# A change to a kernel

A Trainium2 kernel in Tile. Each change is traced through the code before it is run; then its result is given, and at the end why.

## The inputs

From the reference program:

~~~python
D_MODEL = 1024
BATCH = 1
SEQ = 256
DEPTH = 2
HEAD_DIM = 64
A_HEADS = 6
B_HEADS = 5
C_HEADS = 5
MIX_WIDTH = (A_HEADS + B_HEADS + C_HEADS) * HEAD_DIM
DILATED_PATTERNS = ((128, 1), (512, 4), (2048, 16))
MLA_Q_RANK = 256
MLA_KV_RANK = 128
MLA_NOPE_DIM = 64
MLA_ROPE_DIM = 32
MLA_V_DIM = HEAD_DIM
IDX_HEADS = 8
IDX_DIM = 64
IDX_ROPE_DIM = 32
TOPK_MAX = 256
D_FF = 2816
MACARON_WEIGHT = 0.5
N_BUCKETS = 32
MAX_DISTANCE = 128
ROPE_THETA = 10000.0
QBLOCK = 128
RMS_EPS = 1e-6
N_MOD = 9
NEG_INF = -1e30
IN_SPLITS = (A_HEADS * HEAD_DIM, A_HEADS * HEAD_DIM, A_HEADS * HEAD_DIM,
             MLA_Q_RANK, MLA_KV_RANK, MLA_ROPE_DIM,
             C_HEADS * HEAD_DIM, C_HEADS * HEAD_DIM, C_HEADS * HEAD_DIM,
             IDX_HEADS * IDX_DIM, IDX_DIM, IDX_HEADS)
IN_WIDTH = sum(IN_SPLITS)
kernel_name = 'hybrid_dilated_mla_dsa_macaron_adaln'
~~~

The reference program's inputs, by name, type and shape:

~~~text
x: float32 [1, 256, 1024]
c: float32 [1, 1024]
positions: int32 [1, 256]
rel_bias: float32 [32, 11]
ada_w: float32 [2, 1024, 9216]
ada_b: float32 [2, 9216]
norm_ffn1: float32 [2, 1024]
ffn1_w_gu: float32 [2, 1024, 5632]
ffn1_w_down: float32 [2, 2816, 1024]
norm_mix: float32 [2, 1024]
w_in: float32 [2, 1024, 3112]
mla_q_norm: float32 [2, 256]
mla_w_uq: float32 [2, 256, 480]
mla_kv_norm: float32 [2, 128]
mla_w_ukv: float32 [2, 128, 640]
idx_k_norm: float32 [2, 64]
w_out: float32 [2, 1024, 1024]
norm_ffn2: float32 [2, 1024]
ffn2_w_gu: float32 [2, 1024, 5632]
ffn2_w_down: float32 [2, 2816, 1024]
final_norm: float32 [1024]
~~~

## The kernel

This version passes the check below. Parts that the changes do not touch are left out, as marked.

~~~python
from contextlib import ExitStack
import numpy as np
import concourse.bass as bass
import concourse.tile as tile
from concourse import mybir
from concourse._compat import with_exitstack
from concourse.masks import make_identity
F32 = mybir.dt.float32
F32R = mybir.dt.float32r
I32 = mybir.dt.int32
AF = mybir.ActivationFunctionType
ALU = mybir.AluOpType
PSUM = bass.MemoryType.PSUM
DRAM = bass.MemoryType.DRAM
P = 128
DEPTH = 2
D = 1024
KD = D // P
T = 256
NT = T // P
DFF = 2816
NB = DFF // 256
HD = 64
AH, BH, CH = 6, 5, 5
EPS = 1e-6
HP = 400
SKEW = 2
FIRST_WOUT = 5
HOLDS = 'pppv'
PIN_AT = 3
TURN_AT = 3
DIRECT = 2
LAG = 100
PIN_DOWN = 4
PIN_WOUT = 1
SPAN = 6
ACT_SHARE = 3
LEAD_HOLD = 4
JOB_PARTS = [10, 11, 10, 9]
LEAD = ['x', 'n', 'S0', 'C0', 'S1', 'C1', 'S2', 'C2', 'S3', 'C3', 's0', 'm0', 'a', 'C4', 'C5', 'b', 'f0', 'S4', 'S5', 'm1', 's1', 'f1']
STEPS = [['a0', 'M0', 'M1', 'q1', 'q2', 'i0', 'q4', 'q3', 'q0', 'b1', 'i2', 'b3', 'a1', 'b0', 'j0', 'i4', 'b4', 'a2', 'i6', 'v0', 'r0', 'b2', 'r1', 'v1', 'h2', 'c0', 'c1', 'j1', 'c2', 'r2', 'c3', 'h0', 'j2', 'h4', 'r3', 'r4', 'j3', 'V0', 'V1', 'r5', 'c4', 'r6', 'j4', 'r7', 'm0', 'j5', 'p2', 'j6', 'z0', 'C0', 'p0', 'w0', 'p1', 'w2', 'w1', 'j7', 'p3', 'w3', 'C4', 'p4', 'C2', 'w4'], ['M0', 'M1', 'q4', 'q2', 'q0', 'q1', 'a0', 'i0', 'i2', 'q3', 'b1', 'a1', 'b0', 'i4', 'a2', 'b4', 'i6', 'b3', 'v0', 'r0', 'j0', 'v1', 'b2', 'h0', 'r1', 'c0', 'r2', 'c1', 'h2', 'c2', 'j1', 'j2', 'j3', 'r3', 'c3', 'h4', 'j4', 'j5', 'r4', 'r5', 'r6', 'r7', 'c4', 'V0', 'V1', 'm0', 'C2', 'z0', 'p0', 'p1', 'C0', 'j6', 'p2', 'C4', 'w0', 'p3', 'w2', 'j7', 'p4', 'w3', 'w4', 'w1']]
RS = 0
SG = 1
PL = 1
TK = 1
IO = 0
EGA = 1
PTB = 4
EN = 5
CB = 6
HB = 5
SCE = 'SV'
HO = 0
RE = 0
DFS = [[1, 2, 2], [1, 2, 1]]
DWS = [[1, 1, 2], [1, 1, 1]]
TICKS = ['abcvVhC', 'abcvVhCw']
DN = 0
NEB = 3
ADA_PLAN = 'G1.SC2.SH2.SC3.SH3,G2,G3.1SC1.1SH1.1SC2,1SH2.1G1.1SC3.1SH3,1G2,1G3'
NEG = -1e30
TOPK = T // 4
IDXH = 8
QA, KA, VA, CQ, CKV, KR, QC, KC, VC, IQ, IK, IW = (
    0, 384, 768, 1152, 1408, 1536, 1568, 1888, 2208, 2528, 3040, 3104)
IN_W = 3112
G1W = 488
SH1, SC1, G1, SH2, SC2, G2, SH3, SC3, G3 = range(9)
MOD_COLS = (SH1, SC1, SH2, SC2, SH3, SC3)
NCOLS = 8 + DEPTH * 24 + DEPTH * len(MOD_COLS) * KD
ROPE_INV = [1.0, 0.5623413324356079, 0.3162277638912201, 0.17782793939113617,
            0.10000000149011612, 0.05623413249850273, 0.03162277489900589, 0.017782794311642647,
            0.009999999776482582, 0.005623413249850273, 0.003162277629598975, 0.0017782794311642647,
            0.0010000000474974513, 0.000562341301701963, 0.0003162277571391314, 0.00017782794020604342]
BUCKET_FIRST = [0, 1, 2, 3, 4, 5, 6, 7, 8, 9, 10, 11, 12, 13, 14, 15,
                16, 19, 21, 24, 27, 31, 35, 40, 46, 52, 59, 67, 77, 87, 99, 113]
def ada_unit(l, v, i):
    return ("kc", "ada_w", l, (2 * i, 2 * i + 2), [(v * D, D)])
def ada_span(l, v, k, nk, c, w):
    return ("kc", "ada_w", l, (k, k + nk), [(v * D + c, w)])
def gu_unit(name, l, b, side):
    if b == 0:
        return ("kc", name, l, (4 * side, 4 * side + 4), [(0, 256), (DFF, 256)])
    return ("ck", name, l, (0, KD), [(side * DFF + b * 256, 256)])
def dn_unit(name, l, b):
    return ("kc", name, l, (2 * b, 2 * b + 2), [(0, D)])
def win_unit(l, kind, ks, segs):
    return (kind, "w_in", l, ks, segs)
def wo_unit(l, c0, c1):
    return ("rows", "w_out", l, (c0, c1), [(0, D)])
def up_unit(l, part):
    return ("up", part, l, None, None)
def unit_len(u):
    kind, name, l, ks, segs = u
    if kind == "up":
        return 2 * 480 if name == "uq" else 640
    if kind == "rows":
        return 2 * D
    return (ks[1] - ks[0]) * sum(n for _, n in segs)
def unit_data(u, inp):
    kind, name, l, ks, segs = u
    if kind == "up" and name == "uq":
        return inp["mla_w_uq"][l].reshape(2, P, 480).transpose(1, 0, 2).reshape(P, -1)
    if kind == "up":
        return inp["mla_w_ukv"][l].reshape(P, BH, 2, HD).transpose(0, 2, 1, 3).reshape(P, -1)
    w = inp[name][l]
    if kind == "rows":
        return np.concatenate([w[c * P:(c + 1) * P] for c in ks], axis=1)
    w = w[ks[0] * P:ks[1] * P]
    w = np.concatenate([w[:, c:c + n] for c, n in segs], axis=1)
    nk = ks[1] - ks[0]
    if kind == "kc":
        return w.reshape(nk, P, -1).transpose(1, 0, 2).reshape(P, -1)
    return w.reshape(nk, P, -1, P).transpose(1, 2, 0, 3).reshape(P, -1)
def g1_units(l):
    segs = [(CQ, 384), (IK, 64), (KR, 32), (IW, 8)]
    return [win_unit(l, "kc", (0, 4), segs), win_unit(l, "kc", (4, 8), segs)]
def g2_units(l):
    return [win_unit(l, "kc", (0, 4), [(IQ, 512)]), win_unit(l, "kc", (4, 8), [(IQ, 512)])]
def c_units(l):
    return [win_unit(l, "ck", (0, 8), [(QC, 256)]), win_unit(l, "ck", (0, 8), [(QC + 256, 256)]),
            win_unit(l, "ck", (0, 8), [(QC + 512, 128)]), win_unit(l, "kc", (0, 4), [(VC, 320)]),
            win_unit(l, "kc", (4, 8), [(VC, 320)])]
def a_units(l):
    return [win_unit(l, "ck", (0, 8), [(QA + P * j, P), (KA + P * j, P)]) for j in range(3)]
def av_units(l):
    return [win_unit(l, "kc", (0, 4), [(VA, 384)]), win_unit(l, "kc", (4, 8), [(VA, 384)])]
WO_ORDER = [(0, 1), (2, 3), (4, 5), (6, 7)]
class Stream:
    def __init__(self):
        self.units = []
    def add(self, u):
        self.units.append(u)
def spread(n, parts, i):
    return n * (i + 1) // parts - n * i // parts
@with_exitstack
def trunk(ctx, tc, stream, x, cols, rows, positions, rel_bias, ada_b, final_norm, onehot, addc, inv, out, order):
    nc = tc.nc
    V, S, G, SY = nc.vector, nc.scalar, nc.gpsimd, nc.sync
# ... lines 140 to 142 left out
        def matmul(*a, **k):
            last_pe[0] = nc.tensor.matmul(*a, **k)
            return last_pe[0]
        @staticmethod
        def transpose(*a, **k):
            last_pe[0] = nc.tensor.transpose(*a, **k)
            return last_pe[0]
    cst = ctx.enter_context(tc.tile_pool(name="cst", bufs=1))
    wk = ctx.enter_context(tc.tile_pool(name="wk", bufs=2))
    ps = ctx.enter_context(tc.tile_pool(name="ps", bufs=4, space=PSUM))
    dr = ctx.enter_context(tc.tile_pool(name="dr", bufs=1, space=DRAM))
    off = [0]
    cnt = [0]
    def nm(s):
        cnt[0] += 1
        return f"{s}_{cnt[0]}"
    def load(u, tag="raw", parts=1):
        n = unit_len(u)
        if tag == "raw":
            t = wk.tile([P, 2048], F32, tag="raw", name=nm("raw"), bufs=3)
        else:
            t = x4(nm("up"))
        src = stream[off[0]:off[0] + P * n].rearrange("(p n) -> p n", p=P)
        for q in range(parts):
            qs = slice(q * n // parts, (q + 1) * n // parts)
            SY.dma_start(t[:, qs], src[:, qs])
        off[0] += P * n
        order.append(u)
        return t
    def three(tag, name):
        return wk.tile([P, 384], F32, tag=tag, name=name, bufs=NEB)
    def x4(name, dt=F32):
        return wk.tile([P, D], dt, tag="x4", name=name, bufs=8)
    def split(src, big=False):
        n = src.shape[1]
        if big:
            hi, lo = x4(nm("xhi"), F32R), x4(nm("xlo"), F32R)
        else:
            hi = wk.tile([P, 1024], F32R, tag="hi", name=nm("hi"), bufs=6)
            lo = wk.tile([P, 1024], F32R, tag="lo", name=nm("lo"), bufs=6)
        ia = S.copy(hi[:, :n], src)
        iv = V.tensor_sub(lo[:, :n], src, hi[:, :n].bitcast(F32))
        hd = queue.pop(0) if queue else hold
        if hd:
            after(ia, hd[0])
            after(iv, hd[1])
        return hi, lo
    hold, prior, queue = [], [], []
    def first_holds():
        d = {"p": prior[1], "z": marks['z', 0], "v": marks['v', 0], "w": marks.get(('v', 1)), "y": marks.get(('z', 1))}
        queue[:] = [[prior[0], d[c]] if prior else [] for c in HOLDS]
    def after(ins, first):
        tc.add_manual_dep(ins.ins, first.ins.name, mybir.DependencyInfo(
            mybir.DependencyClass.Sync, mybir.DependencyReason.SCHED_ONLY), reason="order")
    def split_unit(t, n, big=False):
        h = n // 2
        return [split(t[:, 0:h], big), split(t[:, h:n], big)]
    def psB():
        return ps.tile([P, 512], F32, tag="B", name=nm("pb"))
    def psA():
        return ps.tile([P, 512], F32, tag="A", name=nm("pa"))
    def mm3(o, a, b, asl, bsl, first, last):
        ah, al = a
        bh, bl = b
        i = PE.matmul(o, ah[asl], bh[bsl], start=first, stop=False)
        PE.matmul(o, ah[asl], bl[bsl], start=False, stop=False)
        PE.matmul(o, al[asl], bh[bsl], start=False, stop=last)
        return i
    def passes(o, t, w, nT, between=None):
        seq = []
        for k in range(KD + PL):
            if k < KD:
                seq += [(k, 0, 0), (k, 0, 1)]
            if k >= PL:
                seq.append((k - PL, 1, 0))
        for i, (k, x, y) in enumerate(seq):
            if between and i == 3 * TURN_AT:
                between(m)
            ws, cs = w(k)
            m = PE.matmul(o, nT[x][:, k, t * P:(t + 1) * P], ws[y][:, cs], start=(i == 0), stop=(i == len(seq) - 1))
            if between and i == 3 * PIN_AT:
                after(m, last_t[0])
    h = []
    for t in range(NT):
        ht = cst.tile([P, D], F32, name=f"h{t}")
        h.append(ht)
    colt = cst.tile([P, NCOLS], F32, name="colt")
    SY.dma_start(colt, cols)
    pos_i = cst.tile([P, NT], I32, name="pos_i")
    SY.dma_start(pos_i, positions)
    invt = cst.tile([P, 16], F32, name="invt")
    SY.dma_start(invt, bass.AP(tensor=inv.tensor, offset=inv.offset, ap=[[0, P], [1, 16]]))
    ident = cst.tile([P, P], F32, name="ident")
    make_identity(nc, ident)
    identr = cst.tile([P, P], F32R, name="identr")
    V.tensor_copy(identr, ident)
    ones_f = three("neg", name="ones_f")[:, 0:P]
    V.memset(ones_f, 1.0)
    onec = cst.tile([P, 1], F32, name="onec")
    V.memset(onec, 1.0)
    ones_r = cst.tile([P, P], F32R, name="ones_r")
    V.tensor_copy(ones_r, ones_f)
    mhalf = cst.tile([P, 4], F32, name="mhalf")
    V.memset(mhalf, -0.5)
    mone = cst.tile([P, 2], F32, name="mone")
    V.memset(mone, -1.0)
    invn = cst.tile([P, 3], F32, name="invn")
    for i, w in enumerate((256, 128, 64)):
        V.memset(invn[:, i:i + 1], 1.0 / w)
    cond = cst.tile([P, KD], F32, name="cond")
    S.activation(cond, colt[:, 0:8], AF.Silu)
    def rsqrt(dst, src):
        G.tensor_tensor(dst, src, mhalf[:, :src.shape[1]], op=ALU.pow)
    cosf = cst.tile([P, NT, 32], F32, name="cosf")
    sinf = cst.tile([P, NT, 32], F32, name="sinf")
    def rope_tables():
        pos = cst.tile([P, NT], F32, name="pos")
        V.tensor_copy(pos, pos_i)
        a = cst.tile([P, NT, 16], F32, name="rt_a")
        k = cst.tile([P, NT, 16], F32, name="rt_k")
        kh = cst.tile([P, NT, 16], F32, name="rt_kh")
        kl = cst.tile([P, NT, 16], F32, name="rt_kl")
        for t in range(NT):
            V.tensor_scalar(a[:, t], invt, pos[:, t:t + 1], None, op0=ALU.mult)
        magic = 1.5 * 2.0 ** 23
        two_pi = 2.0 * np.pi
        def bits(v, n):
            e = np.floor(np.log2(abs(v)))
            q = 2.0 ** (e - n + 1)
            return float(np.round(v / q) * q)
        c1 = bits(two_pi, 11)
        c2 = bits(two_pi - c1, 11)
        c3 = float(np.float32(two_pi - c1 - c2))
        V.tensor_scalar(k, a, 1.0 / two_pi, None, op0=ALU.mult)
        V.tensor_scalar(k, k, magic, None, op0=ALU.add)
        V.tensor_scalar(k, k, -magic, None, op0=ALU.add)
        V.tensor_scalar(kh, k, 1.0 / 4096.0, None, op0=ALU.mult)
        V.tensor_scalar(kh, kh, magic, None, op0=ALU.add)
        V.tensor_scalar(kh, kh, -magic, None, op0=ALU.add)
        V.tensor_scalar(kh, kh, 4096.0, None, op0=ALU.mult)
        V.tensor_sub(kl, k, kh)
        for m, c in ((kh, c1), (kl, c1), (kh, c2), (kl, c2), (k, c3)):
            V.scalar_tensor_tensor(a, m, -c, a, op0=ALU.mult, op1=ALU.add)
        lim = 3.1415925
        V.tensor_scalar(a, a, lim, -lim, op0=ALU.min, op1=ALU.max)
        V.tensor_scalar(k, a, -1.0, None, op0=ALU.mult)
        V.tensor_tensor(kl, a, k, op=ALU.max)
        V.tensor_scalar(kl, kl, -1.0, float(np.pi / 2), op0=ALU.mult, op1=ALU.add)
        S.activation(sinf[:, :, 16:32], a, AF.Sin)
        S.activation(cosf[:, :, 0:16], kl, AF.Sin)
        V.tensor_copy(cosf[:, :, 16:32], cosf[:, :, 0:16])
        V.tensor_scalar(sinf[:, :, 0:16], sinf[:, :, 16:32], -1.0, None, op0=ALU.mult)
    nbias = AH + CH + 1
    biasm = cst.tile([P, nbias, T], F32, name="biasm")
    bias_state = {}
    def bias_rows():
        rb = cst.tile([32, nbias], F32, name="rb")
        V.memset(rb, 0.0)
        G.dma_start(rb[:, 0:AH + CH], rel_bias)
        oh = x4("oh")
        G.dma_start(oh[0:32, 0:512], onehot)
        g = x4("gtab")
        G.dma_start(g[0:nbias, 512:1024], addc)
        bias_state["in"] = rb, oh, g
    def bias_store():
        rb, oh, g = bias_state["in"]
        p = psB()
        PE.matmul(p[0:nbias, :], rb, oh[0:32, 0:512], start=True, stop=True)
        V.tensor_add(g[0:nbias, 0:512], p[0:nbias, :], g[0:nbias, 512:1024])
        scr = dr.tile([nbias, 512], F32, name="scr")
        G.dma_start(scr, g[0:nbias, 0:512])
        src = scr[:, :]
        bias_state["rev"] = []
        for q in range(nbias // 4):
            s = x4(nm("brev"))
            G.dma_start(s.rearrange("p (h j) -> p h j", h=4),
                        bass.AP(tensor=src.tensor, offset=src.offset + q * 4 * 512, ap=[[1, P], [512, 4], [1, T]]))
            bias_state["rev"].append(s)
    def bias_flip():
        for q, s in enumerate(bias_state["rev"]):
            v = s.rearrange("p (h j) -> p h j", h=4)
            V.tensor_copy(biasm[:, 4 * q:4 * q + 4, :], bass.AP(tensor=v.tensor, offset=v[:, :, T - 1:T].offset,
                                                               ap=[v.ap[0], [T, 4], [-1, T]]))
    class Ada:
        def __init__(self, l, v):
            self.l, self.v, self.i = l, v, 0
            self.acc = None
        def step(self):
            l, v, i = self.l, self.v, self.i
            gate = v in (G1, G2, G3)
            if i == 0:
                self.acc = wk.tile([P, D], F32, tag="acc", name=nm("acc"), bufs=1)
# ... lines 335 to 338 left out
            for kk in range(2):
                k = 2 * i + kk
                src = raw[:, kk * D:(kk + 1) * D]
                if k == 0 and not gate:
                    iv = V.tensor_scalar(self.acc, src, cond[:, 0:1], None, op0=ALU.mult)
                else:
                    iv = V.scalar_tensor_tensor(self.acc, src, cond[:, k:k + 1], self.acc, op0=ALU.mult, op1=ALU.add)
                if hold:
                    after(iv, hold[1])
# ... lines 348 to 350 left out
        def finish(self):
            l, v, acc = self.l, self.v, self.acc
            if v in (G1, G2, G3):
                hi, lo = split(acc)
                g = wk.tile([P, D], F32, tag="gate", name=nm("gate"), bufs=1)
# ... lines 356 to 363 left out
            m = wk.tile([P, KD], F32, tag="modc", name=nm("modc"), bufs=8)
            for j in range(2):
                p = psB()
                for k in range(4):
                    PE.transpose(p[:, k * P:(k + 1) * P], acc[:, (4 * j + k) * P:(4 * j + k + 1) * P], ident)
                V.reduce_sum(m[:, 4 * j:4 * j + 4], p.rearrange("p (k q) -> p k q", k=4), axis=mybir.AxisListType.X)
            b = MOD_COLS.index(v)
            b0 = 8 + DEPTH * 24 + (l * len(MOD_COLS) + b) * KD
            V.tensor_add(m, m, colt[:, b0:b0 + KD])
            if v in (SC1, SC2, SC3):
                s = {SC1: 0, SC2: 1, SC3: 2}[v]
                gc = colt[:, 8 + 24 * l + 8 * s:16 + 24 * l + 8 * s]
                V.scalar_tensor_tensor(m, m, 1.0, gc, op0=ALU.add, op1=ALU.mult)
            mods[l, v] = m
    spans = ((0, SPAN), (SPAN, KD))
    prs = []
    class Lead:
        def __init__(self, v, rows):
            self.v, self.rows = v, rows
            self.acc = x4(nm("lead"))
            self.p = {}
            self.m = mods[0, v] = wk.tile([P, KD], F32, tag="modc", name=nm("modc"), bufs=8)
        def part(self, i):
            j = i // 4
            c0, c1 = spans[j]
            w = (c1 - c0) * P
            nk = 2 if j == 0 else 1024 // w
            k0 = (i % 4) * nk
            raw = load(ada_span(0, self.v, k0, nk, c0 * P, w), "x4" if j else "raw", parts=2)
            if self.rows and i % 4 == 0:
                for c in range(c0 * P, c1 * P, 512):
                    self.p[c] = psB()
            with tc.high_priority(offset=HP):
                for k in range(k0, k0 + nk):
                    src = raw[:, (k - k0) * w:(k - k0 + 1) * w]
                    cd = cond[:, k:k + 1]
                    acc = self.acc[:, c0 * P:c1 * P]
                    if self.rows:
                        for c in range(c0 * P, c1 * P, 512):
                            n = min(512, c1 * P - c)
                            PE.matmul(self.p[c][0:1, 0:n], cd, src[:, c - c0 * P:c - c0 * P + n],
                                      start=(k == 0), stop=(k == KD - 1))
                    elif k == 0:
                        V.tensor_scalar(acc, src, cd, None, op0=ALU.mult)
                    else:
                        self.end = V.scalar_tensor_tensor(acc, src, cd, acc, op0=ALU.mult, op1=ALU.add)
        def cols(self, j):
            c0, c1 = spans[j]
            m = self.m[:, c0:c1]
            with tc.high_priority(offset=HP):
                p = psB()
                b0 = 8 + DEPTH * 24 + MOD_COLS.index(self.v) * KD + c0
                if self.rows:
                    for c in range(c0 * P, c1 * P, 512):
                        n = min(512, c1 * P - c)
                        S.copy(self.acc[0:1, c:c + n], self.p[c][0:1, 0:n])
                for c in range(c0, c1):
                    n = 1 if self.rows else P
                    PE.matmul(p[:, c:c + 1], self.acc[0:n, c * P:(c + 1) * P], onec[0:n], start=True, stop=True)
                V.tensor_add(m, p[:, c0:c1], colt[:, b0:b0 + c1 - c0])
                if self.v == SC1:
                    V.scalar_tensor_tensor(m, m, 1.0, colt[:, 8 + c0:8 + c1], op0=ALU.add, op1=ALU.mult)
    mods = {}
    class Jobs:
        def __init__(self, jobs, parts):
            self.q = [Ada(*j) for j in jobs]
            self.n = 4 * len(jobs)
            self.parts, self.i = parts, 0
        def run(self):
            for _ in range(spread(self.n, self.parts, self.i)):
                self.q[0].step()
                if self.q[0].i == 4:
                    self.q.pop(0)
            self.i += 1
    def rstd_of(t, z):
        ss = wk.tile([P, 4], F32, tag="ss", name=nm("ss"), bufs=4)
        for j in range(2):
            js = slice(j * 512, (j + 1) * 512)
            S.activation(z[:, js], h[t][:, js], AF.Square, scale=1.0 / 32.0, accum_out=ss[:, j:j + 1])
        if RS == 0:
            V.scalar_tensor_tensor(ss[:, 2:3], ss[:, 0:1], EPS, ss[:, 1:2], op0=ALU.add, op1=ALU.add)
        elif RS == 1:
            G.scalar_tensor_tensor(ss[:, 2:3], ss[:, 0:1], EPS, ss[:, 1:2], op0=ALU.add, op1=ALU.add)
        elif RS == 2:
            G.tensor_scalar(ss[:, 2:3], ss[:, 0:1], EPS, None, op0=ALU.add)
            G.tensor_tensor(ss[:, 2:3], ss[:, 2:3], ss[:, 1:2], op=ALU.add)
        elif RS == 3:
            G.tensor_scalar(ss[:, 2:3], ss[:, 0:1], ss[:, 1:2], EPS, op0=ALU.add, op1=ALU.add)
        rsqrt(ss[:, 3:4], ss[:, 2:3])
        return ss[:, 3:4]
    last_t = [None]
    marks = {}
    def norm_a(t, pp=None):
        lead = pp is not None
        z = wk.tile([P, D], F32, tag="tok", name=nm("z"))
        r = rstd_of(t, z)
        pp = pp or [psB() for _ in range(2)]
        for j in range(2):
            js = slice(j * 512, (j + 1) * 512)
            if j == 0:
                marks['z', t] = V.tensor_scalar(z[:, js], h[t][:, js], r, None, op0=ALU.mult)
            else:
                S.activation(z[:, js], h[t][:, js], AF.Copy, scale=r)
        if t == 0 or lead:
            turn(z, pp, lead)
        return z, pp
    def turn(z, pp, lead, behind=None):
        for k in range(KD):
            b, c = (k // 4, k % 4) if lead else (k % 2, k // 2)
            last_t[0] = PE.transpose(pp[b][:, c * P:(c + 1) * P], z[:, k * P:(k + 1) * P], ident)
            if behind and k < 2:
                after(last_t[0], behind)
    def norm_b(t, nT, z, pp, a, sh):
        ts_ = slice(t * P, (t + 1) * P)
        def act(k, dst):
            return S.activation(dst, pp[k % 2][:, k // 2 * P:(k // 2 + 1) * P], AF.Identity, bias=sh[:, k:k + 1], scale=a[:, k:k + 1])
        def dve(k):
            return V.tensor_scalar(z[:, k * P:(k + 1) * P], pp[k % 2][:, k // 2 * P:(k // 2 + 1) * P], a[:, k:k + 1], sh[:, k:k + 1],
                            op0=ALU.mult, op1=ALU.add)
        for k in range(0, KD, 2):
            zz = z[:, k * P:(k + 2) * P].rearrange("p (c t) -> p c t", c=2)
            hs = nT[0][:, k:k + 2, ts_]
            if k < DIRECT and SG:
                act(k, nT[0][:, k, ts_])
                ia = act(k + 1, nT[0][:, k + 1, ts_])
                for i in (k, k + 1):
                    d = dve(i)
                    if SG == 2 and i:
                        after(d, iv)
                    iv = V.tensor_sub(nT[1][:, i, ts_], z[:, i * P:(i + 1) * P], nT[0][:, i, ts_].bitcast(F32))
                continue
            if k < DIRECT:
                act(k, nT[0][:, k, ts_])
                dve(k + 1)
                ia = act(k + 1, nT[0][:, k + 1, ts_])
                dve(k)
            else:
                act(k, z[:, k * P:(k + 1) * P])
                d = dve(k + 1)
                if SG and k == DIRECT:
                    after(d, iv)
                ia = S.copy(hs, zz)
            iv = V.tensor_sub(nT[1][:, k:k + 2, ts_], zz, hs.bitcast(F32))
        marks['v', t] = iv
        marks['a', t] = ia
        return ia, iv
    def mm_pair(p, w, cs, n2, k, first, last):
        i = PE.matmul(p, w[0][:, cs], n2[:, k], start=first, stop=False)
        PE.matmul(p[:, 0:T], w[1][:, cs], n2[:, k, 0], start=False, stop=last)
        return i
    def norm(l, vsc, vsh):
        n2 = wk.tile([P, KD, 2, T], F32R, tag="nT", name=nm("nT"), bufs=1)
        nT = n2[:, :, 0], n2[:, :, 1], n2
        def front():
            with tc.high_priority(offset=HP):
                norm_b(0, nT, *norm_a(0), mods[l, vsc], mods[l, vsh])
            with tc.high_priority(offset=HP - 60):
                return norm_a(1)
        def back(z, pp, m):
            with tc.high_priority(offset=HP - LAG):
                turn(z, pp, False, m)
                return norm_b(1, nT, z, pp, mods[l, vsc], mods[l, vsh])
        return nT, (front, back)
    def residual(t, j, acc, g):
        z = wk.tile([P, 512], F32, tag="half", name=nm("rz"), bufs=HB)
        js = slice(j * 512, (j + 1) * 512)
        with tc.high_priority(offset=HP):
            V.tensor_tensor(z, acc[t][j], g[:, js], op=ALU.mult)
            V.tensor_add(h[t][:, js], h[t][:, js], z)
    def rowacc(acc, t, js_, a, w, first, last):
        ts_ = slice(t * P, (t + 1) * P)
        r = []
        for x, y in ((0, 0), (0, 1), (1, 0)):
            for j in js_:
                r.append(PE.matmul(acc[t][j], a[x][:, ts_], w[y][:, j * 512:(j + 1) * 512],
                                   start=first and x + y == 0, stop=last and x == 1))
        return r
    def chunk_tile():
        return (wk.tile([P, T], F32R, tag="chh", name=nm("chh"), bufs=CB),
                wk.tile([P, T], F32R, tag="chl", name=nm("chl"), bufs=CB))
    def ffn(l, wgu, wdn, nT, norm_fns, jobs, gate_v, first=False, tail=None):
        acc = [[None, None], [None, None]]
        gu_units_, dn_units_, act = {}, {}, {}
        def get_gu(b):
            if b not in gu_units_:
                if b and (IO == 2 or IO == 1 and b == 1):
                    r = [load(gu_unit(wgu, l, b, side)) for side in range(2)]
                    w = [split(r[i % 2][:, i // 2 * 1024:(i // 2 + 1) * 1024]) for i in range(4)]
                    gu_units_[b] = (w[0::2], w[1::2])
                else:
                    gu_units_[b] = tuple(split_unit(load(gu_unit(wgu, l, b, side)), 2048) for side in range(2))
            return gu_units_[b]
        def gu_mm(ps2, f, between=None):
            gg, uu = get_gu(f // 2)
            for i, w in enumerate((gg[f % 2], uu[f % 2])):
                for k in range(KD):
                    if between and 8 * i + k == TK:
                        between(m)
                    m = mm_pair(ps2[i], w, slice(k * P, (k + 1) * P), nT[2], k, k == 0, k == KD - 1)
        def gu_rows(t, between):
            p = psB()
            ws = [w for side in get_gu(0) for w in side]
            passes(p, t, lambda k: (ws[k // 2], slice((k % 2) * 512, (k % 2 + 1) * 512)), nT, between)
            return row_act(p)
        def row_act(p):
            sil = three("neg", name=nm("sil"))[:, 0:T]
            S.activation(sil, p[:, 0:256], AF.Silu)
            pr = three("pe", name=nm("pr"))[:, 0:T]
            prs.append(V.tensor_tensor(pr, sil, p[:, 256:512], op=ALU.mult))
            return pr
        def lead():
            scale, shift = Lead(SC1, True), Lead(SH1, False)
            ws, banks = [], []
            def modulate(j):
                c0, c1 = spans[j]
                for t in range(NT):
                    z, pp = early[t]
                    ts_ = slice(t * P, (t + 1) * P)
                    with tc.high_priority(offset=HP):
                        for k in range(c0, c1):
                            src = pp[k // 4][:, (k % 4) * P:(k % 4 + 1) * P]
                            o = z[:, k * P:(k + 1) * P]
                            a, sh = scale.m[:, k:k + 1], shift.m[:, k:k + 1]
                            hs = nT[0][:, k, ts_]
                            if j:
                                ia = S.activation(hs, src, AF.Identity, bias=sh, scale=a)
                                V.tensor_scalar(o, src, a, sh, op0=ALU.mult, op1=ALU.add)
                                iv = V.tensor_sub(nT[1][:, k, ts_], o, hs.bitcast(F32))
                            elif k % 4 < ACT_SHARE:
                                S.activation(o, src, AF.Identity, bias=sh, scale=a)
                            else:
                                V.tensor_scalar(o, src, a, sh, op0=ALU.mult, op1=ALU.add)
                        if j == 0:
                            for q in range(c0, c1, 4):
                                e = min(q + 4, c1)
                                zz = z[:, q * P:e * P].rearrange("p (c t) -> p c t", c=e - q)
                                hs = nT[0][:, q:e, ts_]
                                ia = S.copy(hs, zz)
                                iv = V.tensor_sub(nT[1][:, q:e, ts_], zz, hs.bitcast(F32))
                for t in range(NT):
                    if j == 0:
                        banks.append(psB())
                    for k in range(c0, c1):
                        a = [n[:, k, t * P:(t + 1) * P] for n in nT[:2]]
                        mm3(banks[t], a, ws[k // 2], slice(None),
                            (slice(None), slice((k % 2) * 512, (k % 2 + 1) * 512)), k == 0, k == KD - 1)
                return ia, iv
            for c in LEAD:
                if c in "ab":
                    ws.extend(split_unit(load(gu_unit(wgu, l, 0, "ab".index(c))), 2048))
                elif c == "x":
                    for t in range(NT):
                        SY.dma_start(h[t], x[t * P:(t + 1) * P, :])
                elif c == "n":
                    pa = [psA() for _ in range(4)]
                    early = [norm_a(t, [pa[t], pa[2 + t]]) for t in range(NT)]
                else:
                    i = int(c[1])
                    if c[0] in "CS":
                        (scale if c[0] == "C" else shift).part(i)
                    elif c[0] in "ms":
                        (scale if c[0] == "m" else shift).cols(i)
                    else:
                        ia, iv = modulate(i)
            gu_units_[0] = (ws[0:2], ws[2:4])
            with tc.high_priority(offset=HP):
                return [row_act(p) for p in banks], ia, iv, shift.end
# ... lines 631 to 643 left out
        def down(f, t, js_):
            return rowacc(acc, t, js_, act[f], dn_units_[f // 2][f % 2], f == 0, f == 2 * NB - 1)
# ... lines 646 to 654 left out
        def rows_act(m=None):
            for f in range(2):
                with tc.high_priority(offset=HP):
                    p = psB()
                    for t in range(NT):
                        i = PE.transpose(p[:, t * P:(t + 1) * P], pr[t][:, f * P:(f + 1) * P], ident)
                        if m:
                            after(i, m)
                    act[f] = chunk_tile()
                    S.copy(act[f][0], p[:, 0:T])
                    V.tensor_sub(act[f][1], p[:, 0:T], act[f][0].bitcast(F32))
# ... lines 666 to 689 left out
                rope_tables()
            hold.clear()
            if b == 1:
                for t in range(NT):
                    for j in range(2):
                        acc[t][j] = psA()
            for bd in ([NB - SKEW - 1] if b == NB - 1 else [b - 1] if 1 <= b < NB - SKEW else []):
                for f in (2 * bd, 2 * bd + 1):
                    for t in range(NT):
                        down(f, t, range(2))
        if tail:
            tail()
        end = []
        for t in range(NT):
            for j in range(2):
                for f in range(2 * (NB - SKEW), 2 * NB):
                    r = down(f, t, [j])
                    if t == 1 and end or t == 0 and j == 1 and f >= 2 * NB - PIN_DOWN:
                        after(r[0], end[0])
                if t == 0:
                    end[:] = r[-1:]
                residual(t, j, acc, mods[l, gate_v])
    def rope_inplace(xv, t, g, eng=None):
        E = eng or V
        if eng is None:
            ta = three("neg", name=nm("ta"))
            tb = three("pe", name=nm("tb"))
        else:
            ta = three("pe", name=nm("tab"))
            tb = ta[:, 192:384]
        t1 = ta[:, 0:32 * g].rearrange("p (g d) -> p g d", g=g)
        t2 = tb[:, 0:32 * g].rearrange("p (g d) -> p g d", g=g)
        E.tensor_tensor(t1, xv, cosf[:, t, None, :].to_broadcast([P, g, 32]), op=ALU.mult)
        E.tensor_tensor(t2[:, :, 0:16], xv[:, :, 16:32], sinf[:, t, None, 0:16].to_broadcast([P, g, 16]), op=ALU.mult)
        E.tensor_tensor(t2[:, :, 16:32], xv[:, :, 0:16], sinf[:, t, None, 16:32].to_broadcast([P, g, 16]), op=ALU.mult)
        E.tensor_tensor(xv, t1, t2, op=ALU.add)
    def mixer(l, nT, norm_fns, jobs):
        sl = slice(None)
        gains = wk.tile([P, 448], F32, tag="gains", name=nm("gains"), bufs=1)
        SY.dma_start(gains, bass.AP(tensor=rows.tensor, offset=rows.offset + l * 448, ap=[[0, P], [1, 448]]))
        def tok_proj(p, t, ws, w0, width):
            k = 0
            nk = sum(n for _, n in ws)
            for w, n in ws:
                for i in range(n):
                    a = (nT[0][:, k, t * P:(t + 1) * P], nT[1][:, k, t * P:(t + 1) * P])
                    wv = w0(i)
                    m = PE.matmul(p, a[0], w[0][:, wv], start=(k == 0), stop=False)
                    PE.matmul(p, a[0], w[1][:, wv], start=False, stop=False)
                    PE.matmul(p, a[1], w[0][:, wv], start=False, stop=(k == nk - 1))
                    k += 1
        def kc_split(units):
            ws = []
            for u in units:
                n = unit_len(u)
                nk = u[3][1] - u[3][0]
                for w in split_unit(load(u), n):
                    ws.append((w, nk // 2))
            return ws, n // nk
        def tok_full(t, units_ws, width, between=None):
            p = psA()
            if units_ws is w1:
                passes(p[:, 0:width], t, lambda k: (units_ws[k // 2][0], slice((k % 2) * width, (k % 2 + 1) * width)), nT,
                       between)
                return p
            tok_proj(p[:, 0:width], t, units_ws, lambda i: slice(i * width, (i + 1) * width), width)
            return p
        zp = norm_fns[0]()
        first_holds()
        w1, wd1 = kc_split(g1_units(l))
        kn, iw = [], []
        ikr, cqk = [], []
        for t in range(NT):
            p = tok_full(t, w1, wd1, (lambda m: norm_fns[1](*zp, m)) if t == 0 else None)
            st = wk.tile([P, 12], F32, tag="st", name=nm("st"), bufs=2)
            cc = wk.tile([P, 488], F32, tag="cc", name=nm("cc"), bufs=2)
            for i, (a, b) in enumerate(((0, 256), (256, 384), (384, 448))):
                S.activation(cc[:, a:b], p[:, a:b], AF.Square, accum_out=st[:, i:i + 1])
            V.tensor_tensor(st[:, 3:6], st[:, 0:3], invn, op=ALU.mult)
            V.tensor_scalar(st[:, 6:9], st[:, 3:6], EPS, None, op0=ALU.add)
            rsqrt(st[:, 9:12], st[:, 6:9])
            for i, (a, b) in enumerate(((0, 256), (256, 384), (384, 448))):
                V.scalar_tensor_tensor(cc[:, a:b], p[:, a:b], st[:, 9 + i:10 + i], gains[:, a:b],
                                       op0=ALU.mult, op1=ALU.mult)
            S.copy(cc[:, 448:480], p[:, 448:480])
            S.activation(cc[:, 480:488], p[:, 480:488], AF.Copy, scale=float(IDXH ** -0.5 * HD ** -0.5))
            rope_inplace(bass.AP(tensor=cc.tensor, offset=cc[:, 384:385].offset, ap=[cc[:, 384:385].ap[0], [64, 2], [1, 32]]), t, 2)
            cqk.append(cc)
            rep = three("neg", name=nm("rep"))[:, 0:P].rearrange("p (a b) -> p a b", a=2)
            V.tensor_copy(rep, cc[:, None, 384:448].to_broadcast([P, 2, HD]))
            ikr.append(rep)
        w2, wd2 = kc_split(g2_units(l))
        tok = []
        for t in range(NT):
            tk = wk.tile([P, D], F32, tag="tok", name=nm("iqq"))
            p = tok_full(t, w2, wd2)
            S.copy(tk[:, 0:512], p)
            rope_inplace(tk[:, 0:512].rearrange("p (g d) -> p g d", g=8)[:, :, 0:32], t, 8)
            tok.append(tk)
        uq = load(up_unit(l, "uq"), "acc")
        ukv = load(up_unit(l, "ukv"), "acc")
        c4 = x4(nm("cT"))
        cT = c4[:, 0:768].rearrange("p (c t) -> p c t", c=3)
        ikT = c4[:, 768:1024]
        for t in range(NT):
            ts_ = slice(t * P, (t + 1) * P)
            p = psB()
            for i in range(3):
                PE.transpose(p[:, i * P:(i + 1) * P], cqk[t][:, i * P:(i + 1) * P], ident)
            PE.transpose(p[:, 384:512], ikr[t].rearrange("p a b -> p (a b)"), ident)
            S.copy(cT[:, :, ts_], p[:, 0:384].rearrange("p (c t) -> p c t", c=3))
            V.tensor_copy(ikT[:, ts_], p[:, 384:512])
        iqT = x4(nm("iqT")).rearrange("p (c t) -> p c t", c=4)
        for t in range(NT):
            p = psB()
            for i in range(4):
                PE.transpose(p[:, i * P:(i + 1) * P], tok[t][:, i * P:(i + 1) * P], ident)
            S.copy(iqT[:, :, t * P:(t + 1) * P], p.rearrange("p (c t) -> p c t", c=4))
        causal = biasm[:, nbias - 1, :]
        work = wk.tile([P, 384], F32, tag="work", name=nm("work"), bufs=1)
        msk = wk.tile([P, 384], F32R, tag="msk", name=nm("msk"), bufs=1)
        def index_pair(hh):
            pp = [psB(), psB()]
            for a, b in ((0, 128), (128, 384)):
                for i in range(2):
                    hs = slice(i * 64, i * 64 + 64)
                    PE.matmul(pp[i][:, a:b], iqT[hs, hh // 2, a:a + 128], ikT[hs, 0:b - a], start=True, stop=True)
            for i in range(2):
                rel = three("neg", nm("rel"))
                S.activation(rel, pp[i][:, 0:384], AF.Relu)
                for t, (a, b) in enumerate(((0, 128), (128, 384))):
                    other = causal[:, 128:256] if t == 0 else causal
                    V.scalar_tensor_tensor(work[:, a:b], rel[:, a:b], cqk[t][:, 480 + hh + i:481 + hh + i],
                                           other if hh + i == 0 else work[:, a:b], op0=ALU.mult, op1=ALU.add)
        def topk_round(r):
            m8 = wk.tile([P, 2, 8], F32, tag="m8", name=nm("m8"), bufs=1)
            for t, (a, b) in enumerate(((0, 128), (128, 384))):
                V.max(m8[:, t], work[:, a:b])
                V.match_replace(work[:, a:b], m8[:, t], work[:, a:b], -3.4e38)
        def topk_mask(_):
            V.tensor_scalar(msk, work, -3.2e38, -(2.0 ** 100), op0=ALU.is_gt, op1=ALU.mult)
        kt2 = x4(nm("ktok"))
        ktok, vB = [], x4(nm("vB"))[:, 0:768].rearrange("p (t c) -> p t c", t=NT)
        def mla_proj(t):
            ts_ = slice(t * P, (t + 1) * P)
            p = psA()
            for i in range(2):
                PE.matmul(p[:, 0:480], cT[:, i, ts_], uq[:, i * 480:(i + 1) * 480], start=(i == 0), stop=(i == 1))
            S.activation(tok[t][:, 512:992], p[:, 0:480], AF.Copy, scale=float(96 ** -0.5))
            rope_inplace(tok[t][:, 512:992].rearrange("p (g d) -> p g d", g=BH)[:, :, 64:96], t, BH, G)
            kt = kt2[:, t * 480:(t + 1) * 480]
            ktv = kt.rearrange("p (g d) -> p g d", g=BH)
            p = psA()
            PE.matmul(p[:, 0:320], cT[:, 2, ts_], ukv[:, 0:320], start=True, stop=True)
            S.copy(ktv[:, :, 0:64], p[:, 0:320].rearrange("p (g d) -> p g d", g=BH))
            p = psA()
            PE.matmul(p[:, 0:320], cT[:, 2, ts_], ukv[:, 320:640], start=True, stop=True)
            S.copy(vB[:, t, 0:320], p[:, 0:320])
            G.tensor_copy(ktv[:, :, 64:96], cqk[t][:, None, 448:480].to_broadcast([P, BH, 32]))
            ktok.append(kt)
        def wchunk(p, w, c0):
            for k in range(KD):
                mm3(p[:, c0:c0 + 256], w, (nT[0][:, k], nT[1][:, k]), (sl, slice(k * P, (k + 1) * P)), sl,
                    k == 0, k == KD - 1)
        def qk_tiles():
            return [c for n in ("q", "k") for x in [x4(nm(n))] for c in (x[:, 0:256], x[:, 256:512], x[:, 512:768])]
# ... lines 856 to 858 left out
        def c_chunk(i):
# ... lines 860 to 869 left out
            for half in range(2):
                src = p[half * 64:half * 64 + 64, 0:256]
                s = 2 * i + half
                if s < CH:
                    S.activation(qkC[s // 2][(s % 2) * 64:(s % 2) * 64 + 64, :], src, AF.Copy, scale=0.125)
                else:
                    j = s - CH
                    S.copy(qkC[3 + j // 2][(j % 2) * 64:(j % 2) * 64 + 64, :], src)
        vals = {}
        def c_values(t):
            if t == 0:
                vals["c"] = kc_split(cu[3:5])
                vals["C"] = x4(nm("vC"))[:, 0:768].rearrange("p (t c) -> p t c", t=NT)
            p = tok_full(t, *vals["c"])
            S.copy(vals["C"][:, t, 0:320], p[:, 0:320])
        def a_values(t):
            if t == 0:
                vals["a"] = kc_split(av_units(l))
                vals["A"] = x4(nm("vA"))[:, 0:768].rearrange("p (t c) -> p t c", t=NT)
            p = tok_full(t, *vals["a"])
            S.copy(vals["A"][:, t, :], p[:, 0:384])
        done, ends, oT = {}, {}, {}
        DF, DW, TICK = DFS[l], DWS[l], TICKS[l]
        def heads(kind, use_mask, items):
            banks = [psB() for _ in items]
            for a, b in ((0, 128), (128, 384)):
                if use_mask:
                    for p in banks:
                        PE.matmul(p[:, a:b], identr, msk[:, a:b], start=True, stop=False)
                for p, (qT, kT, *_) in zip(banks, items):
                    PE.matmul(p[:, a:b], qT[:, a:a + 128], kT[:, 0:b - a], start=not use_mask, stop=True)
            for n, (p, (_, _, *rest)) in enumerate(zip(banks, items)):
                head(kind, n, p, *rest)
        def head(kind, n, p, v, hv, bias, hout, ptbank=psB):
            neg = three("neg", name=nm("neg"))
            sm = wk.tile([P, 6], F32, tag="sm", name=nm("sm"), bufs=4)
            for t, (a, b) in enumerate(((0, 128), (128, 384))):
                V.tensor_tensor_reduce(out=neg[:, a:b], in0=p[:, a:b], in1=bias[:, 128:256] if t == 0 else bias,
                                       op0=ALU.add, op1=ALU.min, scale=-1.0, scalar=3.0e38, accum_out=sm[:, t:t + 1])
            pe = three("pe", name=nm("pe"))
            for t, (a, b) in enumerate(((0, 128), (128, 384))):
                S.activation(pe[:, a:b], neg[:, a:b], AF.Exp, bias=sm[:, t:t + 1], scale=-1.0,
                             accum_out=sm[:, 2 + t:3 + t])
            if RE:
                G.tensor_tensor(sm[:, 4:6], sm[:, 2:4], mone, op=ALU.pow)
            else:
                V.reciprocal(sm[:, 4:6], sm[:, 2:4])
# ... lines 917 to 921 left out
                        {'V': V, 'G': G}[SCE[t]].tensor_scalar(pe[:, a:b], pe[:, a:b], sm[:, 4 + t:5 + t], None, op0=ALU.mult)
            later(DF[kind] + 1 + n * DN, lambda: finish_head(kind, pe, ptbank, hout, v, hv))
        def finish_head(kind, pe, ptbank, hout, v, hv):
# ... lines 925 to 930 left out
            if hout == AH + BH - 1:
                pT = wk.tile([P, 512], F32, tag="half", name=nm("pT"), bufs=HB)[:, 0:384]
            else:
                pT = wk.tile([P, 384], F32, tag="pT", name=nm("pT"), bufs=PTB)
# ... lines 935 to 955 left out
        def qk_headB(hh):
            p = psB()
            for t in range(NT):
                PE.transpose(p[0:96, t * P:(t + 1) * P], tok[t][:, 512 + hh * 96:512 + (hh + 1) * 96], ident)
                PE.transpose(p[0:96, 256 + t * P:256 + (t + 1) * P], ktok[t][:, hh * 96:(hh + 1) * 96], ident)
            qk = wk.tile([P, 512], F32, tag="half", name=nm("qkB"), bufs=HB)[0:96, :]
            S.copy(qk, p[0:96, :])
            qkB[hh] = qk
        au = a_units(l)
        def a_chunk(j):
            if j == 0:
                qkA.extend(qk_tiles())
            w = split_unit(load(au[j]), 2048)
            p = psA()
            wchunk(p, w[0], 0)
            wchunk(p, w[1], 256)
            S.activation(qkA[j], p[:, 0:256], AF.Copy, scale=0.125)
            S.copy(qkA[3 + j], p[:, 256:512])
        def headB(i):
            heads(0, False, [(qkB[i][:, 0:256], qkB[i][:, 256:512], vB, i, causal, AH + i, psA)])
        def headC(i):
            heads(2, True, [(qkC[j // 2][j % 2 * 64:j % 2 * 64 + 64, :], qkC[3 + j // 2][j % 2 * 64:j % 2 * 64 + 64, :],
                             vals["C"], j, biasm[:, AH + j, :], AH + BH + j) for j in range(i, min(i + 2, CH))])
        def headA(i):
            heads(1, False, [(qkA[j // 2][j % 2 * 64:j % 2 * 64 + 64, :], qkA[3 + j // 2][j % 2 * 64:j % 2 * 64 + 64, :],
                              vals["A"], j, biasm[:, j, :], j, psA) for j in range(i, i + 2)])
        acc = [[None, None], [None, None]]
        wo = {}
        def prep(ci):
            if ci % 2 == 0:
                u = wo_unit(l, *WO_ORDER[ci // 2])
                wo[ci], wo[ci + 1] = split_unit(load(u), 2048, ci == 6)
        def wout(ci, t, js_):
            return rowacc(acc, t, js_, oT[ci], wo[ci], ci == 0, ci == 7)
        def open_acc(_):
            for t in range(NT):
                for j in range(2):
                    acc[t][j] = psA()
        def wout_all(ci):
            for t in range(NT):
                wout(ci, t, range(2))
# ... lines 997 to 1000 left out
        def later(n, f):
            pend.append([n, f])
        def flush():
            for q in list(pend):
                if q[0] <= 0:
                    pend.remove(q)
                    q[1]()
        def tick():
            for q in pend:
                q[0] -= 1
            flush()
# ... lines 1012 to 1034 left out
    def load_final():
        final.append(wk.tile([P, D], F32, tag="acc", name="fn", bufs=1))
        SY.dma_start(final[0], bass.AP(tensor=final_norm.tensor, offset=final_norm.offset, ap=[[0, P], [1, D]]))
# ... lines 1038 to 1048 left out
    for t in range(NT):
        z = wk.tile([P, D], F32, tag="tok", name=nm("fz"))
# ... lines 1051 to 1055 left out
def shape_tables():
    i = np.arange(512)
    d = i - 127
    bucket = np.searchsorted(np.asarray(BUCKET_FIRST), np.maximum(d, 0), side="right") - 1
    onehot = ((bucket[None, :] == np.arange(32)[:, None]) & (d >= 0)[None, :]).astype(np.float32)
    cnt = (d >= 0) * ((d <= 128).astype(int) + (d % 4 == 0) + (d % 16 == 0))
    la = np.where(cnt > 0, np.log(np.maximum(cnt, 1)), NEG).astype(np.float32)
    lc = np.where(d >= 0, 0.0, NEG).astype(np.float32)
    return onehot, np.stack([la] * AH + [lc] * (CH + 1))
def build(order, arrays, out_shape):
    import concourse.bacc as bacc
    nc = bacc.Bacc("TRN2", target_bir_lowering=False, num_devices=1)
    aps = {n: nc.dram_tensor(f"in_{n}_dram", s, mybir.dt.from_np(np.dtype(t)), kind="ExternalInput").ap()
           for n, (s, t) in arrays.items()}
    o = nc.dram_tensor("out_0_dram", out_shape, F32, kind="ExternalOutput").ap()
    with tile.TileContext(nc, schedule_with_timeline_sim=True) as tc:
        trunk(tc, aps["stream"], aps["x"], aps["cols"], aps["rows"], aps["positions"], aps["rel_bias"],
              aps["ada_b"], aps["final_norm"], aps["onehot"], aps["addc"], aps["inv"], o, order)
    return nc
_STREAM_LEN = DEPTH * (D * 9 * D + 2 * (D * 2 * DFF + DFF * D) + D * IN_W + D * D + 256 * 480 + 128 * 640)
def kernel(**inputs):
# ... lines 1077 to 1089 left out
    }
    specs = {n: (a.shape, a.dtype) for n, a in arrays.items()}
    specs["stream"] = ((_STREAM_LEN,), np.float32)
    order = []
# ... lines 1094 to 1106 left out
~~~

## The check

Each version is built for the chip and then run in the instruction-level simulator with its race detector on. The run must end, and the outputs must be finite and agree with the reference within bounds. A version can fail by a data race, a semaphore race, a deadlock, NaN or inf, wrong values, a read of memory that it has not written, or a refusal by the build. The simulator fills memory that was never written with NaN and refuses most reads of bytes that still belong to an earlier tile. Tile gives a tile its slot at its first write; tiles of one tag take their slots in the order in which the code first writes them, while other ready work may be reordered; a deadlock over slots is found when the kernel is built.

## Change 1, to the kernel above

~~~diff
--- before.py
+++ after.py
@@ -39,7 +39,6 @@
 JOB_PARTS = [10, 11, 10, 9]
 LEAD = ['x', 'n', 'S0', 'C0', 'S1', 'C1', 'S2', 'C2', 'S3', 'C3', 's0', 'm0', 'a', 'C4', 'C5', 'b', 'f0', 'S4', 'S5', 'm1', 's1', 'f1']
 STEPS = [['a0', 'M0', 'M1', 'q1', 'q2', 'i0', 'q4', 'q3', 'q0', 'b1', 'i2', 'b3', 'a1', 'b0', 'j0', 'i4', 'b4', 'a2', 'i6', 'v0', 'r0', 'b2', 'r1', 'v1', 'h2', 'c0', 'c1', 'j1', 'c2', 'r2', 'c3', 'h0', 'j2', 'h4', 'r3', 'r4', 'j3', 'V0', 'V1', 'r5', 'c4', 'r6', 'j4', 'r7', 'm0', 'j5', 'p2', 'j6', 'z0', 'C0', 'p0', 'w0', 'p1', 'w2', 'w1', 'j7', 'p3', 'w3', 'C4', 'p4', 'C2', 'w4'], ['M0', 'M1', 'q4', 'q2', 'q0', 'q1', 'a0', 'i0', 'i2', 'q3', 'b1', 'a1', 'b0', 'i4', 'a2', 'b4', 'i6', 'b3', 'v0', 'r0', 'j0', 'v1', 'b2', 'h0', 'r1', 'c0', 'r2', 'c1', 'h2', 'c2', 'j1', 'j2', 'j3', 'r3', 'c3', 'h4', 'j4', 'j5', 'r4', 'r5', 'r6', 'r7', 'c4', 'V0', 'V1', 'm0', 'C2', 'z0', 'p0', 'p1', 'C0', 'j6', 'p2', 'C4', 'w0', 'p3', 'w2', 'j7', 'p4', 'w3', 'w4', 'w1']]
-RS = 0
 SG = 1
 PL = 1
 TK = 1
@@ -242,8 +241,6 @@
     V.memset(onec, 1.0)
     ones_r = cst.tile([P, P], F32R, name="ones_r")
     V.tensor_copy(ones_r, ones_f)
-    mhalf = cst.tile([P, 4], F32, name="mhalf")
-    V.memset(mhalf, -0.5)
     mone = cst.tile([P, 2], F32, name="mone")
     V.memset(mone, -1.0)
     invn = cst.tile([P, 3], F32, name="invn")
@@ -251,8 +248,6 @@
         V.memset(invn[:, i:i + 1], 1.0 / w)
     cond = cst.tile([P, KD], F32, name="cond")
     S.activation(cond, colt[:, 0:8], AF.Silu)
-    def rsqrt(dst, src):
-        G.tensor_tensor(dst, src, mhalf[:, :src.shape[1]], op=ALU.pow)
     cosf = cst.tile([P, NT, 32], F32, name="cosf")
     sinf = cst.tile([P, NT, 32], F32, name="sinf")
     def rope_tables():
@@ -440,16 +435,9 @@
         for j in range(2):
             js = slice(j * 512, (j + 1) * 512)
             S.activation(z[:, js], h[t][:, js], AF.Square, scale=1.0 / 32.0, accum_out=ss[:, j:j + 1])
-        if RS == 0:
-            V.scalar_tensor_tensor(ss[:, 2:3], ss[:, 0:1], EPS, ss[:, 1:2], op0=ALU.add, op1=ALU.add)
-        elif RS == 1:
-            G.scalar_tensor_tensor(ss[:, 2:3], ss[:, 0:1], EPS, ss[:, 1:2], op0=ALU.add, op1=ALU.add)
-        elif RS == 2:
-            G.tensor_scalar(ss[:, 2:3], ss[:, 0:1], EPS, None, op0=ALU.add)
-            G.tensor_tensor(ss[:, 2:3], ss[:, 2:3], ss[:, 1:2], op=ALU.add)
-        elif RS == 3:
-            G.tensor_scalar(ss[:, 2:3], ss[:, 0:1], ss[:, 1:2], EPS, op0=ALU.add, op1=ALU.add)
-        rsqrt(ss[:, 3:4], ss[:, 2:3])
+            if j == 0:
+                G.tensor_scalar(ss[:, 2:3], ss[:, 0:1], EPS, None, op0=ALU.add)
+        G.tensor_scalar(ss[:, 3:4], ss[:, 1:2], ss[:, 2:3], -0.5, op0=ALU.add, op1=ALU.pow)
         return ss[:, 3:4]
     last_t = [None]
     marks = {}
@@ -766,8 +754,7 @@
             for i, (a, b) in enumerate(((0, 256), (256, 384), (384, 448))):
                 S.activation(cc[:, a:b], p[:, a:b], AF.Square, accum_out=st[:, i:i + 1])
             V.tensor_tensor(st[:, 3:6], st[:, 0:3], invn, op=ALU.mult)
-            V.tensor_scalar(st[:, 6:9], st[:, 3:6], EPS, None, op0=ALU.add)
-            rsqrt(st[:, 9:12], st[:, 6:9])
+            G.tensor_scalar(st[:, 9:12], st[:, 3:6], EPS, -0.5, op0=ALU.add, op1=ALU.pow)
             for i, (a, b) in enumerate(((0, 256), (256, 384), (384, 448))):
                 V.scalar_tensor_tensor(cc[:, a:b], p[:, a:b], st[:, 9 + i:10 + i], gains[:, a:b],
                                        op0=ALU.mult, op1=ALU.mult)
~~~

### Trace

1. The diff, hunk by hunk.
 - Hunk 1 removes the constant `RS`.
 - Hunk 2 removes the `cst` tile `mhalf` ([P, 4] F32, 16 bytes a partition) and its memset.
 - Hunk 3 removes the helper `rsqrt`, a GpSimd `tensor_tensor` with `ALU.pow`.
 - Hunk 4, in `rstd_of`: the V `scalar_tensor_tensor` into `ss[:, 2:3]` goes; a G `tensor_scalar` computes `ss[:, 2:3] = ss[:, 0:1] + EPS` inside the loop at j == 0; a G `tensor_scalar` with a pointer scalar and an immediate writes `ss[:, 3:4]`. Tag "ss", bufs=4, [P, 4].
 - Hunk 5, in `mixer`: the V add into `st[:, 6:9]` and `rsqrt` become one G `tensor_scalar` from `st[:, 3:6]` to `st[:, 9:12]`. Tag "st", bufs=2, [P, 12].

2. Do removed names still have users? `RS` was read in `rstd_of` only, in the printed lines, and those branches are gone. `mhalf` was read in `rsqrt` only. `rsqrt(` was called in `rstd_of` and in the `for t in range(NT)` loop of `mixer`; both calls are replaced. The final norm at the end of `trunk` begins `z = wk.tile([P, D], F32, tag="tok", name=nm("fz"))` and its next lines 1051 to 1055 are left out. That place has a `z` tile like the one `rstd_of(t, z)` wants, so a call of `rstd_of` fits, but the lines are not visible. `rstd_of` keeps its name, parameters and returned slice `ss[:, 3:4]`, so such a call stays valid. Nothing printed refers to a lost name.

3. Arithmetic in `rstd_of`. Each Square has scale 1/32, so each element is h²/1024, and the accumulations over 512 columns give `ss0` and `ss1` with ss0 + ss1 = mean of squares over 1024. Before: (ss0 + EPS) + ss1, then the power -0.5. After: `ss2 = ss0 + EPS`; `ss3 = (ss1 + ss2) ^ -0.5`. The operand order is in0 = `ss[:, 1:2]`, scalar1 = `ss[:, 2:3]`, scalar2 = -0.5, op0 add, op1 pow. The form is (in0 op0 scalar1) op1 scalar2, the same as in `V.tensor_scalar(kl, kl, -1.0, float(np.pi / 2), op0=ALU.mult, op1=ALU.add)`, which gives pi/2 minus kl. So pow takes the sum as base and -0.5 as exponent. For a mean of 1.0 the result is about 0.9999995, as before. The sum is at least EPS = 1e-6, so the power stays finite, at most 1000.

4. Who writes `ss` columns before they are read? Trip j = 0: the Square writes `z[:, 0:512]` and `ss[:, 0:1]`, then G reads `ss[:, 0:1]` and writes `ss[:, 2:3]`. Trip j = 1: the Square writes `z[:, 512:1024]` and `ss[:, 1:2]`; the `if` does not fire. After the loop, G reads columns 1 and 2 and writes column 3. All columns read have been written. The column assigned by G at j = 0 is different from column 1, which ScalarE writes next, so the two may overlap in time on disjoint bytes. If the dependency tracking is coarser than bytes, it adds an edge from G to the second Square; that edge points forward in code order and closes no loop.

5. Is the G to G read-after-write a race? The second G instruction reads `ss[:, 2:3]` as a pointer scalar, written by the G instruction before it in this routine. The Trainium skill's GPSIMD page says consecutive Pool instructions are not a barrier between Q7 cores, and that reading partitions another core wrote needs a semaphore. Here both instructions cover partitions 0 to 127 from start partition 0, so core k reads only the 16 partitions it wrote itself. In addition, Tile tracks RAW by access history and emits the semaphores, including on a same-engine pair; the pointer scalar is an AP operand of the instruction as the tensor input is. No `tile_critical` surrounds it. The earlier kernel also had the branch `G.tensor_scalar(ss[:, 3:4] ...)` forms as options, though unused ones, so they prove nothing. The printed lines leave no unordered access.

6. Is pow legal in `tensor_scalar` on GpSimd? The old call was `G.tensor_tensor(dst, src, mhalf..., op=ALU.pow)`, so GpSimd evaluates pow in the tensor-tensor form. The new form uses pow as op1 with an immediate, after op0 add. The Trainium skill does not say which ALU ops the tensor-scalar form has on this engine. add and pow are both arithmetic ops, so there is no mixing of bitwise and arithmetic. All operands are F32 in SBUF; none is PSUM, which GpSimd could not reach: `ss` and `st` come from `wk`, the default SBUF pool. Mixed pointer and immediate scalars: the DVE page says an immediate is fp32 whatever the other scalar's dtype, and the pointer here is fp32 as well. This remains the one place where a refusal could come from, with no printed line that establishes it.

7. Arithmetic in `mixer`. `st[:, 0:3]` holds sums of squares over 256, 128 and 64 columns; V multiplies by `invn` = 1/256, 1/128, 1/64 into `st[:, 3:6]`. G then computes (st + EPS)^-0.5 on three columns into `st[:, 9:12]`, equal shapes [P, 3]. The readers `st[:, 9 + i:10 + i]` for i = 0, 1, 2 take columns 9, 10, 11. Columns 6 to 8 have lost their writer; their only reader was `rsqrt(st[:, 9:12], st[:, 6:9])`, also gone. No unwritten column is read.

8. Orders carried by removed instructions. The V add in `rstd_of` put a V step between ScalarE and G; now G depends on ScalarE directly, twice. The consumers `V.tensor_scalar(z[:, js], h[t][:, js], r, ...)` and `S.activation(..., AF.Copy, scale=r)` read column 3 and depend on G as before. `marks['z', t]` is still that V instruction, and no removed instruction was handed to `after`.

9. Can the schedule now close a cycle through slots? The "ss" tile gets its slot at the first Square's accumulator write, unchanged; its last access is still the consumers of column 3. The "st" slot starts at the first Square in `mixer`. No tile is added and no first-write order changes. Manual edges point from earlier code to later code: `turn(z, pp, False, m)` places the t = 1 transposes behind m, and the new G instruction of t = 1 sits before that in `norm_a(1)`. GpSimd's queue also holds the `G.dma_start` calls and rope work; the new G op at j = 0 waits only for one Square, which itself waits on `h[t]` and the z slot. The old G op waited on both Squares, so the new wait is a subset of the old ones.

10. Does losing the memset of `mhalf` affect others? It frees 16 bytes a partition (more after padding), and moves later addresses only. `mone` keeps its own memset.

11. Forecast. No hazard, lost writer or changed value turned up; rounding differs at most in the last bits. The riskiest new access is the pointer scalar `ss[:, 2:3]` read by G right after G wrote it, closed by the line `G.tensor_scalar(ss[:, 2:3], ss[:, 0:1], EPS, None, op0=ALU.add)` covering the same 128 partitions of the same tracked tile. The remaining doubt is a build refusal of add followed by pow on GpSimd. A pass is expected.

Verdict before the run: it passes the check (chance of passing: 90 in 100).

### Result

The version was refused by the build.

~~~text
AssertionError: tensor_scalar on nc.gpsimd: op0=add and op1=pow must each be one of bypass, add, subtract, mult, max, min, is_equal, is_gt, is_ge, is_le, is_lt, the Pool engine's TENSOR_SCALAR op set (neuron-cc: NCC_IXCG966 "Instruction engine check failed (Pool)"; a bit-vector op pair is a Vector-engine-only form there, NCC_IBIR766). not_equal and the bit-vector ops run on nc.vector.tensor_scalar; divide, pow, mod and abs_max on neither engine's tensor_scalar
  line 635, in ffn: pr, ia, iv, shift_end = lead()
  line 607, in lead: early = [norm_a(t, [pa[t], pa[2 + t]]) for t in range(NT)]
  line 447, in norm_a: r = rstd_of(t, z)
  line 440, in rstd_of: G.tensor_scalar(ss[:, 3:4], ss[:, 1:2], ss[:, 2:3], -0.5, op0=ALU.add, op1=ALU.pow)
~~~

## Trying a fix

Step 6 left this open and only suspected it. The message refuses the `G.tensor_scalar` in `rstd_of` that writes `ss[:, 3:4]` with `op0=ALU.add, op1=ALU.pow`: add is in the Pool set for `tensor_scalar`, pow is not. Change 1 brought it in by folding the power into that form. Its line in `mixer` that writes `st[:, 9:12]` has the same pair, and the build stopped before reaching it. Moving them to `V` is no cure, since the message rules pow out of both engines' `tensor_scalar`. The repair supplies pow through GpSimd's `tensor_tensor`, which the passing kernel used, so `mhalf` and `rsqrt` return. The adds stay on GpSimd, the first still inside the loop, and columns 6 to 8 of `st` get their writer back.

~~~diff
--- before.py
+++ after.py
@@ -242,4 +242,6 @@
     ones_r = cst.tile([P, P], F32R, name="ones_r")
     V.tensor_copy(ones_r, ones_f)
+    mhalf = cst.tile([P, 4], F32, name="mhalf")
+    V.memset(mhalf, -0.5)
     mone = cst.tile([P, 2], F32, name="mone")
     V.memset(mone, -1.0)
@@ -249,4 +251,6 @@
     cond = cst.tile([P, KD], F32, name="cond")
     S.activation(cond, colt[:, 0:8], AF.Silu)
+    def rsqrt(dst, src):
+        G.tensor_tensor(dst, src, mhalf[:, :src.shape[1]], op=ALU.pow)
     cosf = cst.tile([P, NT, 32], F32, name="cosf")
     sinf = cst.tile([P, NT, 32], F32, name="sinf")
@@ -438,5 +442,6 @@
             if j == 0:
                 G.tensor_scalar(ss[:, 2:3], ss[:, 0:1], EPS, None, op0=ALU.add)
-        G.tensor_scalar(ss[:, 3:4], ss[:, 1:2], ss[:, 2:3], -0.5, op0=ALU.add, op1=ALU.pow)
+        G.tensor_tensor(ss[:, 2:3], ss[:, 2:3], ss[:, 1:2], op=ALU.add)
+        rsqrt(ss[:, 3:4], ss[:, 2:3])
         return ss[:, 3:4]
     last_t = [None]
@@ -755,5 +760,6 @@
                 S.activation(cc[:, a:b], p[:, a:b], AF.Square, accum_out=st[:, i:i + 1])
             V.tensor_tensor(st[:, 3:6], st[:, 0:3], invn, op=ALU.mult)
-            G.tensor_scalar(st[:, 9:12], st[:, 3:6], EPS, -0.5, op0=ALU.add, op1=ALU.pow)
+            G.tensor_scalar(st[:, 6:9], st[:, 3:6], EPS, None, op0=ALU.add)
+            rsqrt(st[:, 9:12], st[:, 6:9])
             for i, (a, b) in enumerate(((0, 256), (256, 384), (384, 448))):
                 V.scalar_tensor_tensor(cc[:, a:b], p[:, a:b], st[:, 9 + i:10 + i], gains[:, a:b],
~~~

Both `tensor_scalar` calls on GpSimd now carry add alone, and pow runs in the `tensor_tensor` form that already passed the build. The sum (ss0 + EPS) + ss1 is unchanged, and `mhalf` restores exactly its old 16 bytes a partition. No slot's first write moves. The new risk is timing: the adds on GpSimd can shift the order of ready work against the manual edges and expose a deadlock or race. That weighs little. Chance of passing: 90 in 100.

The patched version passed the check.

The build accepts the patched version and the simulator finds no race or wrong value; it was not run on a chip. The patch cures the fault. Given up are the fold of add and power into one instruction, at both places, and the removal of `mhalf` and `rsqrt`. What stays of the change is that `RS` and its branches are gone and that the adds run on GpSimd, the one of `EPS` in `rstd_of` placed in the code before the second Square. The `mixer` hunk was not tested alone.

## Why change 1 failed

The case turns on which ops the `tensor_scalar` form takes on GpSimd. Its set holds add but not pow, and only the build's message gives it. Before the change the power ran as a `tensor_tensor` against `mhalf`, a form with which the kernel passes, and that protected both places.

On GpSimd `G.tensor_scalar(ss[:, 2:3], ss[:, 0:1], EPS, None, op0=ALU.add)` was never at fault, and it stands in the patched version.

On a chip. The build refuses this version, so no program exists and nothing reaches a chip.

The trace in hindsight. Step 6 went wrong. It asked the right question, then leaned on "add and pow are both arithmetic ops". That rules out one kind of refusal, a mix of bitwise and arithmetic ops, and not the limit of the engine's own set. Step 11 kept the refusal as a doubt and still forecast a pass.

The printed code gave a hint, not a proof. The passing kernel fills `mhalf` with -0.5 only so that pow can run as `tensor_tensor`, and keeps `mone` for the same form under `RE`, though an immediate would be shorter. In its printed lines no `tensor_scalar` uses pow.

Step 5 says the old branches were "`G.tensor_scalar(ss[:, 3:4] ...)` forms"; the old ones wrote `ss[:, 2:3]`. Its point about cores is sound: both instructions start at the same partition.

To carry over. When a change moves an ALU op from one instruction form to another, check each op against the set of that form on that engine, op0 and op1 alike; on GpSimd here pow is accepted in `tensor_tensor` and refused in `tensor_scalar`. A tile of constants kept only to feed `tensor_tensor` is a reason to suspect such a limit.
